# A change to a kernel

A Trainium2 kernel in Tile for eight cores. Each change is traced through the code before it is run; then its result is given, and at the end why.

## The inputs

From the reference program:

~~~python
D_MODEL = 1024
BATCH = 1
SEQ = 1024
DEPTH = 1
ATTN_HEADS = 8
ATTN_HEAD_DIM = 64
ATTN_V_DIM = 2 * ATTN_HEAD_DIM
ATTN_WIDTH = ATTN_HEADS * 2 * ATTN_HEAD_DIM
Q_BLOCK = 128
CONV_WIDTH = 512
CONV_K = 3
POOL_WINDOWS = (2, 4, 8, 16)
POOL_GROUP = 128
POOL_WIDTH = POOL_GROUP * len(POOL_WINDOWS)
N_BRANCH = 3
D_FF = -(-8 * D_MODEL // (3 * 256)) * 256
EPS = 1e-6
OFF_Q = 0
OFF_K = OFF_Q + ATTN_WIDTH
OFF_V = OFF_K + ATTN_WIDTH
OFF_CB = OFF_V + ATTN_WIDTH
OFF_CC = OFF_CB + CONV_WIDTH
OFF_CH = OFF_CC + CONV_WIDTH
OFF_POOL = OFF_CH + CONV_WIDTH
OFF_GATE = OFF_POOL + POOL_WIDTH
IN_COLS = OFF_GATE + N_BRANCH * D_MODEL
kernel_name = "hybrid_diffattn_conv_pool_gated"
_drawn_inputs = setup_float32
def setup_float32(seed: int = 0) -> dict:
    key = jax.random.key(0)
    ks = jax.random.split(key, 24)
    f32 = jnp.float32
    nrm = lambda k, shape, fan_in: jax.random.normal(k, shape, f32) * fan_in ** -0.5
    gain = lambda k, shape: 1.0 + 0.02 * jax.random.normal(k, shape, f32)
    L, D = DEPTH, D_MODEL
    return {
        "x": jax.random.normal(ks[0], (BATCH, SEQ, D), f32),
        "g_pre_mix": gain(ks[1], (L, D)),
        "w_in": nrm(ks[2], (L, D, IN_COLS), D),
        "b_gate": 0.02 * jax.random.normal(ks[3], (L, N_BRANCH * D), f32),
        "lambda_q1": 0.1 * jax.random.normal(ks[4], (L, ATTN_HEAD_DIM), f32),
        "lambda_k1": 0.1 * jax.random.normal(ks[5], (L, ATTN_HEAD_DIM), f32),
        "lambda_q2": 0.1 * jax.random.normal(ks[6], (L, ATTN_HEAD_DIM), f32),
        "lambda_k2": 0.1 * jax.random.normal(ks[7], (L, ATTN_HEAD_DIM), f32),
        "subln_g": gain(ks[8], (L, ATTN_V_DIM)),
        "w_attn_proj": nrm(ks[9], (L, ATTN_WIDTH, D), ATTN_WIDTH),
        "conv_w": nrm(ks[10], (L, CONV_K, CONV_WIDTH), CONV_K),
        "w_conv_proj": nrm(ks[11], (L, CONV_WIDTH, D), CONV_WIDTH),
        "pool_w": nrm(ks[12], (L, len(POOL_WINDOWS), POOL_GROUP, POOL_GROUP), POOL_GROUP),
        "pool_scale": 1.0 + 0.1 * jax.random.normal(ks[13], (L, POOL_WIDTH), f32),
        "w_pool_proj": nrm(ks[14], (L, POOL_WIDTH, D), POOL_WIDTH),
        "w_out": nrm(ks[15], (L, D, D), D),
        "g_post_mix": gain(ks[16], (L, D)),
        "g_pre_ffn": gain(ks[17], (L, D)),
        "w_gate_up": nrm(ks[18], (L, D, 2 * D_FF), D),
        "w_down": nrm(ks[19], (L, D_FF, D), D_FF),
        "g_post_ffn": gain(ks[20], (L, D)),
    }
def setup_float32(seed=0):
    import zlib
    import numpy as np
    out = dict(_drawn_inputs(seed))
    spreads = {}
    factors = {'b_gate': 8.0,
     'lambda_k1': 4.161,
     'lambda_q2': 4.429,
     'subln_g': 6.254,
     'g_post_mix': 3.472,
     'g_pre_ffn': 3.462,
     'g_post_ffn': 18.538,
     'pool_scale': 2.692}
    for name, (base, spread) in spreads.items():
        noise = np.random.default_rng([zlib.crc32(name.encode()), seed]).standard_normal(out[name].shape)
        drawn = base * np.exp(spread * noise) if base else spread * noise
        out[name] = __import__('jax').numpy.asarray(drawn.astype(out[name].dtype))
    for name, factor in factors.items():
        out[name] = (out[name] * factor).astype(out[name].dtype)
    return out
def setup_inputs():
    return {k: jnp.asarray(v).astype(jnp.bfloat16) for k, v in setup_float32(0).items()}
~~~

## The kernel

This version passes the check below. Parts that the changes do not touch are left out, as marked.

~~~python
import numpy as np
from concourse import mybir
import concourse.bass as bass
from concourse.libnrt import PhysicalAddress, get_dma_mask_from_physical, logical_to_physical_core_id
BF = mybir.dt.bfloat16
F32 = mybir.dt.float32
AF = mybir.ActivationFunctionType
ALU = mybir.AluOpType
AX = mybir.AxisListType
ET = mybir.EngineType
G8 = [list(range(8))]
EPS = 1e-6
NEG = -30000.0
OFF_Q, OFF_K, OFF_V = 0, 1024, 2048
OFF_CB, OFF_CC, OFF_CH, OFF_POOL, OFF_GATE = 3072, 3584, 4096, 4608, 5120
DFF = 2816
KB = 1024
PIECES = ((0, 384), (384, 256), (640, 256), (896, 128))
def input_shard_spec():
    return {}
def _bands():
    bf = mybir.dt.np(BF)
# ... lines 23 to 37 left out
def kernel(tc, ins, outs):
# ... lines 39 to 52 left out
    ):
        def bt(shape, dt, name, off):
            return big.tile(shape, dt, name=name, offset=off)
        def mt(shape, dt, name, off, **kw):
            return mix.tile(shape, dt, name=name, offset=off, **kw)
        def ps1(shape=(128, 512), dt=F32):
            return psp.tile(list(shape), dt, name="b1", tag="b1", bufs=4)
        def pso(dt=F32):
            return ps1((128, 128), dt)[:]
        def ps2():
            return psp.tile([128, 1024], F32, name="b2", tag="b2", bufs=2)
# ... lines 64 to 72 left out
        T = 144
        def ld_x(i):
            sync.dma_start(out=xs(i), in_=x_in[i * 128:(i + 1) * 128, :])
        def ld_w(dst0, n, src0, mul):
            sync.dma_start(
                out=wi[:, :, dst0:dst0 + n],
                in_=w_in[:, bass.ds(pid * mul + src0, n)].rearrange("(k p) n -> p k n", p=128),
            )
        quad = con.tile([128, 128], F32, name="quad")
        rows = con.tile([32, 128], BF, name="rows")
        R_GPRE, R_GFFN, R_PSC, R_BG, R_SUB, R_LAM = 0, 8, 16, 20, 23, 24
        pool.memset(rows[:], 0.0)
        ident = con.tile([128, 128], BF, name="ident")
        maskn = con.tile([128, 128], BF, name="maskn")
        pool.memset(ident[:], 0.0)
        pool.affine_select(out=ident[:], in_=ident[:], compare_op=ALU.not_equal, fill=1.0,
                           base=0, pattern=[[-1, 128]], channel_multiplier=1)
        ones = con.tile([128, 128], F32, name="ones")
        pool.memset(ones[:], 1.0)
        pool.memset(maskn[:], 0.0)
        pool.affine_select(out=maskn[:], in_=maskn[:], compare_op=ALU.is_ge, fill=NEG,
                           base=0, pattern=[[-1, 128]], channel_multiplier=1)
        mhalf = con.tile([128, 1], F32, name="mhalf")
        pool.memset(mhalf[:], -0.5)
        epst = con.tile([128, 1], F32, name="epst")
        pool.memset(epst[:], EPS)
        pool.memset(quad[:], 0.0)
        for k in range(-3, 4):
            pool.affine_select(out=quad[:], in_=quad[:], compare_op=ALU.not_equal, fill=1.0,
                               base=32 * k, pattern=[[-1, 128]], channel_multiplier=1)
        def row(r, src, n=1, w=128):
            sync.dma_start(out=rows[r:r + n, 0:w], in_=src)
        vec = lambda nm: ins[nm][0].rearrange("(c p) -> c p", p=128)
        ld_x(0)
        row(R_GPRE, vec("g_pre_mix"), 8)
        for i in range(1, 4):
            ld_x(i)
# ... lines 110 to 128 left out
        cwb = con.tile([128, 3, 64], BF, name="cwb")
# ... lines 130 to 132 left out
        bands = mt([128, 8, 128], BF, "bands", 23 * KB)
        sync.dma_start(out=bands[:], in_=btab[bass.ds(pid, 1), :, :, :].rearrange("o p a b -> (o p) a b"))
        xown = con.tile([128, 1024], BF, name="xown")
        gpm = con.tile([128, 1024], BF, name="gpm")
        gpf = con.tile([128, 256], BF, name="gpf")
# ... lines 138 to 150 left out
        def ld_gu(t, b):
            n = min(512, DFF - b * 512)
            for u in range(2):
                sync.dma_start(out=t[:, :, u, :n],
                               in_=wgu[:, u * DFF + b * 512:u * DFF + b * 512 + n].rearrange("(k p) n -> p k n", p=128))
        ld_gu(guf[0], 0)
        def rstd_of(dst, ss):
            pool.tensor_scalar(out=dst, in0=ss, scalar1=EPS, scalar2=None, op0=ALU.add)
            pool.tensor_tensor(out=dst, in0=dst, in1=mhalf[:].to_broadcast(list(dst.shape)), op=ALU.pow)
        cols = con.tile([128, 32], F32, name="cols")
# ... lines 161 to 163 left out
        bgh = con.tile([128, 3], F32, name="bgh")
        subs = con.tile([128, 1], F32, name="subs")
        nlam = con.tile([128, 1], F32, name="nlam")
        gprec = con.tile([128, 8], F32, name="gprec")
        def warm(cnt, one=False):
            p = ps1() if one else ps2()
            for n in range(cnt):
                pe.matmul(p[:, 0:128], ident[:], maskn[:], start=True, stop=True)
        def small_g():
            p = psp.tile([128, 2048], BF, name="b2", tag="b2", bufs=2)
            pe.transpose(p[:, 0:8], rows[0:8, :], ident[0:8, 0:8])
            dve.tensor_copy(out=gprec[:], in_=p[:, 0:8])
        lp = con.tile([64, 2], F32, name="lp")
        def small_rest():
            p = ps1((128, 32), BF)
            pe.transpose(p[:], rows[:], ident[0:32, 0:32])
            dve.tensor_copy(out=cols[:], in_=p[:])
            for j in range(2):
                pool.tensor_tensor(out=lp[:, j:j + 1], in0=cols[0:64, R_LAM + 2 * j:R_LAM + 2 * j + 1],
                                   in1=cols[0:64, R_LAM + 2 * j + 1:R_LAM + 2 * j + 2], op=ALU.mult)
        def small_lam():
            p = ps1((128, 2))
            pe.matmul(p[:], ones[0:64, :], lp[:], start=True, stop=True)
            lexp = con.tile([128, 2], F32, name="lexp")
            act.activation(out=lexp[:], in_=p[:], func=AF.Exp)
            dve.scalar_tensor_tensor(out=nlam[:], in0=lexp[:, 1:2], scalar=-0.2, in1=lexp[:, 0:1], op0=ALU.add, op1=ALU.subtract)
            dve.tensor_scalar(out=subs[:], in0=cols[:, R_SUB:R_SUB + 1], scalar1=0.8, scalar2=None, op0=ALU.mult)
            dve.tensor_scalar(out=bgh[:], in0=cols[:, R_BG:R_BG + 3], scalar1=0.5, scalar2=None, op0=ALU.mult)
        xss = con.tile([128, 8], F32, name="xss")
        xr = con.tile([128, 8], F32, name="xr")
        Rb = bt([128, 512], F32, "Rb", 4 * KB)
        dg = bt([128, 8, 128], BF, "dg", 6 * KB)
        xhl = con.tile([128, 8], F32, name="xhl")
        xhb = con.tile([128, 4], BF, name="xhb")
        onesb = con.tile([128, 128], BF, name="onesb")
        pool.memset(onesb[:], 1.0)
        def junk_of(eng, w=1024):
            n = "ja" if eng is act else "jd"
            return tmp.tile([128, 1024], BF, name=n, tag=n, bufs=1)[:, :w]
        def sq(i, eng):
            junk = junk_of(eng)
            if eng is act:
                act.activation(out=junk, in_=xs(i), func=AF.Square, scale=1.0 / 32, accum_out=xss[:, i:i + 1])
            else:
                dve.scalar_tensor_tensor(out=junk, in0=xs(i), scalar=1.0 / 1024, in1=xs(i),
                                         op0=ALU.mult, op1=ALU.mult, accum_out=xss[:, i:i + 1])
        def rs4(h):
            s = slice(4 * h, 4 * h + 4)
            rstd_of(xr[:, s], xss[:, s])
        def xfirst():
            pts = [ps1((128, 1024), BF) for _ in range(4)]
            for i in range(4):
                for c in range(8):
                    pe.transpose(pts[c // 2][:, (c % 2) * 512 + i * 128:(c % 2) * 512 + (i + 1) * 128], xs(i)[:, c * 128:(c + 1) * 128], ident[:])
                sq(i, dve if i % 2 else act)
            rs4(0)
            for c in (0, 4, 1, 5, 2, 6, 3, 7):
                src = pts[c // 2][:, (c % 2) * 512:(c % 2) * 512 + 512]
                if c < 4:
                    dve.tensor_scalar(out=xT[:, c, 0:512], in0=src, scalar1=gprec[:, c:c + 1], scalar2=None, op0=ALU.mult)
                else:
                    act.activation(out=xT[:, c, 0:512], in_=src, func=AF.Copy, scale=gprec[:, c:c + 1])
        def rmm():
            dve.tensor_copy(out=xhb[:], in_=xr[:, 0:4])
            for i in range(4):
                dve.tensor_scalar(out=dg[:, i, :], in0=ident[:], scalar1=xr[:, i:i + 1], scalar2=None, op0=ALU.mult)
            dve.tensor_tensor(out=xhl[:, 0:4], in0=xr[:, 0:4], in1=xhb[:], op=ALU.subtract)
            for i in range(4):
                dve.tensor_scalar(out=dg[:, 4 + i, :], in0=ident[:], scalar1=xhl[:, i:i + 1], scalar2=None, op0=ALU.mult)
            p = ps1()
            for i in range(2):
                pe.matmul(p[:], onesb[:], dg[:, 4 * i:4 * i + 4, :].rearrange("p a b -> p (a b)"), start=(i == 0), stop=(i == 1))
            act.copy(out=Rb[:], in_=p[:])
        def xnorm1():
            rs4(1)
        def xscale1():
            act.activation(out=xs(7), in_=xs(7), func=AF.Copy, scale=xr[:, 7:8])
            for i in range(4, 7):
                dve.tensor_scalar(out=xs(i), in0=xs(i), scalar1=xr[:, i:i + 1], scalar2=None, op0=ALU.mult)
        def xtrans1(c0, c1):
            for c in range(c0, c1, 2):
                pt = ps1((128, 1024), BF)
                for cc_ in range(2):
                    for j in range(4):
                        pe.transpose(pt[:, (4 * cc_ + j) * 128:(4 * cc_ + j + 1) * 128], xsh[1][:, j, (c + cc_) * 128:(c + cc_ + 1) * 128], ident[:])
                for cc_ in range(2):
                    d = xT[:, c + cc_, 512:1024]
                    sr = pt[:, cc_ * 512:(cc_ + 1) * 512]
                    if c % 4 == 0:
                        dve.tensor_scalar(out=d, in0=sr, scalar1=gprec[:, c + cc_:c + cc_ + 1], scalar2=None, op0=ALU.mult)
                    else:
                        act.activation(out=d, in_=sr, func=AF.Copy, scale=gprec[:, c + cc_:c + cc_ + 1])
        qT = bt([128, 1024], BF, "qT", (T + 0) * KB)
        kT = bt([128, 1024], BF, "kT", (T + 2) * KB)
        V = bt([128, 8, 128], BF, "V", (T + 4) * KB)
        def proj_T(col, h):
            p = ps1()
            for n, k in enumerate((0, 4, 1, 5, 2, 6, 3, 7)):
                pe.matmul(p[:], wi[:, k, col:col + 128], xT[:, k, h * 512:(h + 1) * 512], start=(n == 0), stop=(n == 7))
            return p
        def qk(h, col, dst):
            p = proj_T(col, h)
            d = dst[:, h * 512:(h + 1) * 512]
            if h == 0:
                return lambda: dve.scalar_tensor_tensor(out=d, in0=p[:], scalar=1.0 if col else 0.125, in1=Rb[:], op0=ALU.mult, op1=ALU.mult)
            if col:
                dve.tensor_copy(out=d, in_=p[:])
            else:
                act.activation(out=d, in_=p[:], func=AF.Copy, scale=0.125)
        def v_(h):
            p = ps1()
            for j in range(4):
                s = 4 * h + j
                for k in range(8):
                    pe.matmul(p[:, j * 128:(j + 1) * 128], xT[:, k, s * 128:(s + 1) * 128], wi[:, k, 256:384],
                              start=(k == 0), stop=(k == 7))
            if h:
                act.copy(out=V[:, 4:8, :], in_=p[:].rearrange("p (a b) -> p a b", a=4))
                return
            def evac():
                for j in range(4):
                    act.activation(out=V[:, j, :], in_=p[:, j * 128:(j + 1) * 128], func=AF.Copy, scale=xr[:, j:j + 1])
            return evac
        GP = bt([128, 8, 128], BF, "GP", 0)
        Uc = bt([128, 8, 64], F32, "Uc", 2 * KB)
        UW = bt([128, 3, 8, 64], BF, "UW", 8 * KB)
        cps = bt([128, 8, 128], BF, "cps", 11 * KB)
        ucs = []
        def uc():
            for f in ucs:
                f()
            ucs.clear()
        def cp(h, b, two=False, late=False):
            p = ps2()[:, 0:512] if two else ps1()
            for j in range(2):
                s = 4 * h + 2 * b + j
                for k in range(8):
                    pe.matmul(p[:, j * 256:(j + 1) * 256], xT[:, k, s * 128:(s + 1) * 128], wi[:, k, 384:640],
                              start=(k == 0), stop=(k == 7))
            hc = tmp.tile([128, 2, 64], F32, name="hc")
            s0 = 4 * h + 2 * b
            pv = p[:].rearrange("p (a b) -> p a b", a=2)
            if h:
                act.copy(out=GP[:, s0:s0 + 2, :], in_=pv[:, :, 0:128])
                act.copy(out=hc[:], in_=pv[:, :, 192:256])
                dve.tensor_tensor(out=Uc[:, s0:s0 + 2, :], in0=pv[:, :, 128:192], in1=hc[:], op=ALU.mult)
            else:
                for j in range(2):
                    r = xr[:, s0 + j:s0 + j + 1]
                    act.activation(out=GP[:, s0 + j, :], in_=pv[:, j, 0:128], func=AF.Copy, scale=r)
                    act.activation(out=hc[:, j, :], in_=pv[:, j, 192:256], func=AF.Copy, scale=r)
                def umul():
                    for j in range(2):
                        r = xr[:, s0 + j:s0 + j + 1]
                        dve.scalar_tensor_tensor(out=Uc[:, s0 + j, :], in0=pv[:, j, 128:192], scalar=r, in1=hc[:, j, :],
                                                 op0=ALU.mult, op1=ALU.mult)
                ucs.append(umul)
                if not late:
                    uc()
        def taps():
            for j in range(3):
                pool.tensor_tensor(out=UW[:, j], in0=Uc[:], in1=cwb[:, j:j + 1, :].to_broadcast([128, 8, 64]), op=ALU.mult)
        def convpool():
            f = lambda t: t.rearrange("p a b -> p (a b)")
            p = ps1()
            pe.matmul(p[:], ident[:], f(UW[:, 2]), start=True, stop=False)
            pe.matmul(p[:], bands[:, 0, :], f(UW[:, 1]), start=False, stop=False)
            pe.matmul(p[:], bands[:, 1, :], f(UW[:, 0]), start=False, stop=False)
            pe.matmul(p[:, 64:], bands[:, 2, :], f(UW[:, 1, 0:7]), start=False, stop=False)
            pe.matmul(p[:, 64:], bands[:, 3, :], f(UW[:, 0, 0:7]), start=False, stop=True)
            dve.tensor_tensor(out=cps[:, :, 0:64], in0=p[:].rearrange("p (a b) -> p a b", a=8), in1=GP[:, :, 0:64], op=ALU.mult)
            p = ps1()
            pe.matmul(p[:, 0:64], bands[:, 6, :], GP[:, 0, 64:128], start=True, stop=False)
            pe.matmul(p[:, 0:64], bands[:, 7, :], GP[:, 0, 64:128], start=False, stop=True)
            p3 = p[:].rearrange("p (a b) -> p a b", a=8)
            pe.matmul(p3[:, 1:8, :], bands[:, 4, :], GP[:, 1:8, 64:128], start=True, stop=False)
            pe.matmul(p3[:, 1:8, :], bands[:, 5, :], GP[:, 0:7, 64:128], start=False, stop=True)
            act.copy(out=cps[:, :, 64:128], in_=p3)
        ats = bt([128, 8, 128], BF, "ats", (T + 14) * KB)
        atr = mt([128, 8, 128], BF, "atr", 13 * KB)
        cpr = mt([128, 2, 512], BF, "cpr", 15 * KB)
        gts = mt([128, 3, 8, 128], BF, "gts", 0)
        gt2 = mt([128, 8, 2, 128], BF, "gt2", 17 * KB)
        gta = mt([128, 8, 128], BF, "gta", 21 * KB)
        def gate(h, g):
            p = proj_T(640 + g * 128, h)
            t = tmp.tile([128, 512], F32, name="gt", tag="f32s", bufs=2)
            if h == 0:
                dve.tensor_tensor(out=t[:], in0=p[:], in1=Rb[:], op=ALU.mult)
            act.activation(out=t[:], in_=p[:] if h else t[:], func=AF.Tanh, scale=0.5, bias=bgh[:, g:g + 1])
            fins.append(lambda: dve.tensor_scalar(out=gts[:, g, 4 * h:4 * h + 4, :].rearrange("p a b -> p (a b)"), in0=t[:],
                                                  scalar1=0.5, scalar2=0.5, op0=ALU.mult, op1=ALU.add))
        fins = []
        def fin():
            for f in fins:
                f()
            fins.clear()
        st_ = {}
        def S(i):
            W = (i + 1) * 128
            if i < 4:
                s = ps2()
                sc = [s[:, 0:W], s[:, 512:512 + W]]
            else:
                sc = [ps2()[:, 0:W] for _ in range(2)]
            for c in range(2):
                for n0 in range(0, W, 512):
                    n = min(512, W - n0)
                    pe.matmul(sc[c][:, n0:n0 + n], qT[c * 64:(c + 1) * 64, i * 128:W], kT[c * 64:(c + 1) * 64, n0:n0 + n],
                              start=True, stop=(n0 + n < W))
            for c in range(2):
                pe.matmul(sc[c][:, i * 128:W], ident[:], maskn[:], start=False, stop=True)
            nm = tmp.tile([128, 2], F32, name="nm")
            ll = tmp.tile([128, 2], F32, name="ll")
            if i < 4:
                dve.tensor_reduce(out=nm[:], in_=s[:].rearrange("p (c w) -> p c w", c=2)[:, :, 0:W], axis=AX.X, op=ALU.max, negate=True)
            Ps = []
            for c in range(2):
                if i >= 4:
                    dve.tensor_reduce(out=nm[:, c:c + 1], in_=sc[c], axis=AX.X, op=ALU.max, negate=True)
                P = big.tile([128, 1024], BF, name=f"P{c}", tag=f"P{c}", offset=(T + 6 + 4 * c) * KB, bufs=2)
                act.activation(out=P[:, :W], in_=sc[c], func=AF.Exp, bias=nm[:, c:c + 1], accum_out=ll[:, c:c + 1])
                Ps.append(P)
            st_[i] = (Ps, ll)
        def DD(i):
            Ps, ll = st_[i]
            W = (i + 1) * 128
            rr = tmp.tile([128, 1], F32, name="rr")
            dve.reciprocal(out=rr[:], in_=ll[:, 1:2])
            cf = tmp.tile([128, 1], F32, name="cf")
            dve.tensor_scalar(out=cf[:], in0=ll[:, 0:1], scalar1=rr[:], scalar2=nlam[:], op0=ALU.mult, op1=ALU.mult)
            dve.scalar_tensor_tensor(out=Ps[0][:, :W], in0=Ps[1][:, :W], scalar=cf[:], in1=Ps[0][:, :W], op0=ALU.mult, op1=ALU.add)
            le = tmp.tile([128, 1], F32, name="le", tag="le", bufs=4)
            pool.tensor_scalar(out=le[:], in0=ll[:, 0:1], scalar1=ll[:, 0:1], scalar2=EPS, op0=ALU.mult, op1=ALU.mult)
            st_[i] = (Ps[0], le)
        def PT(i):
            Pd, le = st_[i]
            PTt = mix.tile([128, 8, 128], BF, name="PT", tag="PT", offset=6 * KB, bufs=2)
            st_[i] = (PTt, le)
            p = ps1((128, 1024), BF)
            for j in range(i + 1):
                pe.transpose(p[:, j * 128:(j + 1) * 128], Pd[:, j * 128:(j + 1) * 128], ident[:])
            d = PTt[:].rearrange("p a b -> p (a b)")
            W = (i + 1) * 128
            if i in (2, 5):
                act.copy(out=d[:, :W], in_=p[:, :W])
            else:
                dve.tensor_copy(out=d[:, :W], in_=p[:, :W])
        def PV(i):
            PTt, le = st_[i]
            o = pso()
            for j in range(i + 1):
                pe.matmul(o, PTt[:, j, :], V[:, j, :], start=(j == 0), stop=(j == i))
            oj = tmp.tile([128, 128], F32, name="oj")
            oc = tmp.tile([128, 128], F32, name="oc")
            dve.tensor_copy(out=oc[:], in_=o)
            os_ = tmp.tile([128, 1], F32, name="os")
            orr = tmp.tile([128, 1], F32, name="orr")
            act.activation(out=oj[:], in_=oc[:], func=AF.Square, scale=float(128 ** -0.5), accum_out=os_[:])
            pool.tensor_tensor(out=orr[:], in0=os_[:], in1=le[:], op=ALU.add)
            pool.tensor_tensor(out=orr[:], in0=orr[:], in1=mhalf[:], op=ALU.pow)
            st_[i] = (oc[:], orr)
        def yn(i):
            o, orr = st_[i]
            y = tmp.tile([128, 128], BF, name="y")
            dve.tensor_scalar(out=y[:], in0=o, scalar1=orr[:], scalar2=None, op0=ALU.mult)
            st_[i] = y
        def Y(i):
            yt = pso(BF)
            pe.transpose(yt, st_[i][:], ident[:])
            act.activation(out=ats[:, i, :], in_=yt, func=AF.Copy, scale=subs[:])
        st = con.tile([128, 16], F32, name="st")
# ... lines 436 to 441 left out
        mT = mt([128, 8, 128], BF, "mT", 4 * KB)
        def projD(wt, yt, nk, use, two=False, hs=(0, 1)):
            for h in hs:
                p = ps2()[:, 0:512] if two else ps1()
                for d in range(4):
                    for k in range(nk):
                        pe.matmul(p[:, d * 128:(d + 1) * 128], wt[:, k, (4 * h + d) * 128:(4 * h + d + 1) * 128], yt[:, k, :],
                                  start=(k == 0), stop=(k == nk - 1))
                use(h, p)
        def cptrans_a():
            for dst, lo in ((pp2, 64), (cc2, 0)):
                p = ps1((128, 512), BF)
                for j in range(4):
                    pe.transpose(p[:, j * 128:(j + 1) * 128], cpr[:, lo // 64, j * 128:(j + 1) * 128], ident[:])
                if lo:
                    act.copy(out=dst[:].rearrange("p a b -> p (a b)"), in_=p[:])
                else:
                    dve.tensor_copy(out=dst[:].rearrange("p a b -> p (a b)"), in_=p[:])
        def cptrans_b():
            p = ps1()
            for g in range(4):
                pe.matmul(p[:, g * 128:(g + 1) * 128], poolw[:, g, :], pp2[:, g, :], start=True, stop=True)
            dve.tensor_tensor(out=pq[:], in0=v3(p[:]), in1=psc.rearrange("p (a o) -> p a o", o=1).to_broadcast([128, 4, 128]), op=ALU.mult)
        def cproj(h, two=False):
            lates = []
            def use(h, p):
                late = lambda: mul(h, p)
                lates.append(late) if two else late()
            def mul(h, p):
                dve.tensor_tensor(out=v3(m1[:])[:, 4 * h:4 * h + 4], in0=v3(p[:]), in1=gt2[:, 4 * h:4 + 4 * h, 0, :], op=ALU.mult)
            projD(wcp, cc2, 4, use, two, hs=(h,))
            return lates[0] if two else None
        def pproj(h):
            def use(h, p):
                sl = slice(512 * h, 512 * h + 512)
                dve.tensor_tensor(out=v3(m2[:])[:, 4 * h:4 * h + 4], in0=v3(p[:]), in1=gt2[:, 4 * h:4 + 4 * h, 1, :], op=ALU.mult)
                pool.tensor_tensor(out=m1[:, sl], in0=m1[:, sl], in1=m2[:, sl], op=ALU.add)
            projD(wpp, pq, 4, use, hs=(h,))
        with tc.collective(replica_groups=G8, shared_outs=[cpr[:], atr[:], gt2[:], gta[:]], sems=4) as cc:
# ... lines 481 to 491 left out
            v_(0)()
            S(0); S(1); sq(7, dve); small_lam(); xnorm1(); DD(0); DD(1)
            cp(0, 0, late=True); xscale1(); cp(0, 1, True, late=True); PT(0); uc(); PT(1); xtrans1(0, 4); PV(0)
            xtrans1(4, 8); S(2); PV(1); yn(0); DD(2); qk(1, 0, qT); Y(0)
            act.activation(out=junk_of(act), in_=xown[:], func=AF.Square, scale=1.0 / 32, accum_out=st[:, 0:1])
            S(3); yn(1); qk(1, 128, kT); PT(2); DD(3); v_(1); Y(1); PV(2)
            S(7); yn(2); cp(1, 0); PT(3); cp(1, 1); taps(); DD(7); Y(2); PV(3)
            S(6); yn(3); gate(0, 1); PT(7); DD(6); fin(); convpool(); Y(3); PV(7)
            inc = cc.remote_dma_broadcast_einops(cpr[:].rearrange("p t (r c) -> p t r c", r=8), cps[:].rearrange("p s (t c) -> p s t c", t=2),
                                                 remote_sem=cc.sems[0], rearrange="R p S t c -> S p t R c")
            cc.wait_inc(cc.sems[0], inc, acquire=[cpr[:]])
            act.copy(out=guf[1][0:1, 0, 0, 0:1], in_=cps[0:1, 7, 64:65])
            for b in (1, 2):
                ld_gu(guf[b], b)
            S(5); yn(7); gate(0, 2); PT(6); DD(5); gate(1, 1); Y(7); PV(6)
            S(4); yn(6); fin(); gate(1, 2); PT(5); DD(4); gate(0, 0); Y(6); PV(5)
            PT(4); fin()
            inc = cc.remote_dma_broadcast_einops(gt2[:], gts[:, 1:3], remote_sem=cc.sems[3], rearrange="R p g S c -> S p R g c")
            cc.wait_inc(cc.sems[3], inc, acquire=[gt2[:]])
            yn(5); cptrans_a(); gate(1, 0); PV(4); cptrans_b(); fin(); Y(5)
            lates = [cproj(0, True), cproj(1, True)]
            yn(4); Y(4)
            gul = [bt([128, 8, 2, 512 if b < 2 else 256], BF, f"gu{3 + b}", 16 * b * KB) for b in range(3)]
            act.copy(out=gul[0][0:1, 0, 0, 0:1], in_=ats[0:1, 4, 0:1])
            inc = cc.remote_dma_broadcast_einops(atr[:], ats[:], remote_sem=cc.sems[1], rearrange="R p S c -> S p R c")
            cc.wait_inc(cc.sems[1], inc, acquire=[atr[:]])
            inc = cc.remote_dma_broadcast_einops(gta[:], gts[:, 0], remote_sem=cc.sems[2], rearrange="R p S c -> S p R c")
            cc.wait_inc(cc.sems[2], inc, acquire=[gta[:]])
            for f in lates:
                f()
# ... lines 522 to 525 left out
        gus = guf + gul
        wd = [bt([128, 4, 1024], BF, f"wd{k}", (48 + 8 * k) * KB) for k in (2, 3, 0, 1)]
        wd.append(bt([128, 4, 1024], BF, "wd4", 80 * KB))
        wd.append(bt([128, 2, 1024], BF, "wd5", 88 * KB))
        for k in range(6):
            n = 4 if k < 5 else 2
            sync.dma_start(out=wd[k][:], in_=ins["w_down"][0][k * 512:k * 512 + n * 128, :].rearrange("(k p) n -> p k n", p=128))
        def use(h, p):
            for q in range(2):
                g = slice(4 * h + 2 * q, 4 * h + 2 * q + 2)
                dve.tensor_tensor(out=v3(m2[:])[:, g], in0=v3(p)[:, 2 * q:2 * q + 2], in1=gta[:, g, :], op=ALU.mult)
            for q in range(2):
                s = slice(512 * h + 256 * q, 512 * h + 256 * q + 256)
                g = slice(4 * h + 2 * q, 4 * h + 2 * q + 2)
                dve.tensor_tensor(out=mT[:, g, :].rearrange("p a b -> p (a b)"), in0=m1[:, s], in1=m2[:, s], op=ALU.add)
        projD(wap, atr, 8, use, True, hs=(0,))
        projD(wap, atr, 8, use, True, hs=(1,))
        mg = mt([128, 1024], BF, "mg", 10 * KB)
        hT = mt([128, 8, 128], BF, "hT", 8 * KB)
        sx = con.tile([128, 3, 5], F32, name="sx")
        pool.memset(sx[:], 0.0)
        pool.memset(sx[:, 0, 0:1], EPS)
        sm = con.tile([128, 4], F32, name="sm")
# ... lines 549 to 552 left out
        NP = len(PIECES)
        wops = [None] * NP
        two = (True, False, True, True)
        def wout(n, k0=0, k1=8):
            lo, w = PIECES[n]
            if k0 == 0:
                wops[n] = ps2()[:, 0:512] if two[n] else ps1()
            for k in range(k0, k1):
                pe.matmul(wops[n][:, :w], mT[:, k, :], wo[:, k, lo:lo + w], start=(k == 0), stop=(k == 7))
        def wsq(n):
            lo, w = PIECES[n]
            act.activation(out=junk_of(act, w), in_=wops[n][:, :w], func=AF.Square, scale=1.0 / 32, accum_out=sx[:, 0, n + 1:n + 2])
        def wmg(n):
            lo, w = PIECES[n]
            dve.tensor_tensor(out=mg[:, lo:lo + w], in0=wops[n][:, :w], in1=gpm[:, lo:lo + w], op=ALU.mult)
        def wxg(n):
            lo, w = PIECES[n]
            s = slice(lo, lo + w)
            dve.scalar_tensor_tensor(out=junk_of(dve, w), in0=mg[:, s], scalar=2.0 / 1024, in1=xown[:, s], op0=ALU.mult, op1=ALU.mult,
                                     accum_out=sx[:, 2, n + 1:n + 2])
        def wsm(n):
            lo, w = PIECES[n]
            act.activation(out=junk_of(act, w), in_=mg[:, lo:lo + w], func=AF.Square, scale=1.0 / 32, accum_out=sx[:, 1, n + 1:n + 2])
        pool.tensor_scalar(out=st[:, 0:1], in0=st[:, 0:1], scalar1=EPS, scalar2=None, op0=ALU.add)
        wout(0, 0, 4)
        wout(1, 0, 4)
# ... lines 579 to 582 left out
        wout(2)
        wxg(0)
        wsq(2)
        dve.tensor_reduce(out=sm[:, 0:1], in_=sx[:, 0, 0:4], axis=AX.X, op=ALU.add)
        wmg(2)
        wout(3)
        hps = [ps1((128, 256)) for _ in range(4)]
        hp = lambda c: hps[c // 2][:, (c % 2) * 128:(c % 2) * 128 + 128]
        for c in range(8):
            pe.matmul(hp(c), xown[:, c * 128:(c + 1) * 128], ident[:], start=(c % 2 == 0), stop=False)
        wsq(3)
        pool.tensor_tensor(out=st[:, 1:2], in0=sm[:, 0:1], in1=sx[:, 0, 4:5], op=ALU.add)
        pool.tensor_tensor(out=st[:, 2:3], in0=st[:, 1:2], in1=mhalf[:], op=ALU.pow)
        r1 = st[:, 2:3]
        wmg(3)
        for n in range(4):
            wsm(n)
        wxg(1); wxg(2)
        dve.reciprocal(out=st[:, 3:4], in_=st[:, 1:2])
        warm(4)
        dve.tensor_scalar(out=D1[:], in0=ident[:], scalar1=r1, scalar2=None, op0=ALU.mult)
        for c in range(8):
            pe.matmul(hp(c), mg[:, c * 128:(c + 1) * 128], D1[:], start=False, stop=(c % 2 == 1))
        for c in range(0, 8, 2):
            pt = hps[c // 2]
            if c % 4 == 0:
                for j in range(2):
                    act.activation(out=hT[:, c + j, :], in_=pt[:, j * 128:(j + 1) * 128], func=AF.Copy, scale=gffn[:, c + j:c + j + 1])
            else:
                dve.tensor_tensor(out=hT[:, c:c + 2, :], in0=v3(pt[:]), op=ALU.mult,
                                  in1=gffn[:, c:c + 2].rearrange("p (a o) -> p a o", o=1).to_broadcast([128, 2, 128]))
        wxg(3)
        dve.tensor_reduce(out=sm[:, 1:3], in_=sx[:, 1:3, :], axis=AX.X, op=ALU.add)
        dve.tensor_scalar(out=st[:, 5:6], in0=sm[:, 1:2], scalar1=st[:, 3:4], scalar2=st[:, 0:1], op0=ALU.mult, op1=ALU.add)
        dve.tensor_scalar(out=st[:, 6:7], in0=sm[:, 2:3], scalar1=r1, scalar2=st[:, 5:6], op0=ALU.mult, op1=ALU.add)
        pool.tensor_tensor(out=st[:, 4:5], in0=st[:, 6:7], in1=mhalf[:], op=ALU.pow)
        r2 = st[:, 4:5]
        dve.tensor_scalar(out=dr[:], in0=ident[:], scalar1=r2, scalar2=None, op0=ALU.mult)
        xm4 = mt([128, 4, 256], F32, "xm4", 23 * KB)
        def resid(n):
            g, q = n // 4, n % 4
            gs, qs = slice(g * 32, (g + 1) * 32), slice(q * 256, (q + 1) * 256)
            dve.scalar_tensor_tensor(out=xm4[q * 32:(q + 1) * 32, g, :], in0=mg[gs, qs], scalar=r1[gs], in1=xown[gs, qs], op0=ALU.mult, op1=ALU.add)
        hf = mt([128, 22, 128], BF, "hf", 17 * KB)
        for b in range(6):
            nb = 4 if b < 5 else 2
            pgu = []
            rh = hTn if b else hT
            for u in range(2):
                p = ps2() if u else ps1()
                for j in range(nb):
                    if b == 0 and u and j == 1:
                        pr = ps1()
                        pe.matmul(pr[:, 0:128], ones[:], dr[:], start=True, stop=True)
                        act.copy(out=R2[:], in_=pr[:, 0:128])
                        R8 = R2[:].rearrange("p (o b) -> p o b", o=1).to_broadcast([128, 8, 128])
                        pool.tensor_tensor(out=hTn[:, 5:8, :], in0=hT[:, 5:8, :], in1=R8[:, 5:8, :], op=ALU.mult)
                        dve.tensor_tensor(out=hTn[:, 0:5, :], in0=hT[:, 0:5, :], in1=R8[:, 0:5, :], op=ALU.mult)
                    for k in range(8):
                        pe.matmul(p[:, j * 128:(j + 1) * 128], gus[b][:, k, u, j * 128:(j + 1) * 128], rh[:, k, :],
                                  start=(k == 0), stop=(k == 7))
                pgu.append(p)
            n = nb * 128
            t = tmp.tile([128, 512], F32, name="ft", tag="f32s", bufs=2)
            gin = pgu[0][:, :n]
            if b == 0:
                rb4 = R2[:].rearrange("p (o b) -> p o b", o=1).to_broadcast([128, 4, 128])
                gin = mt([128, 512], F32, "g0", 0)[:]
                dve.tensor_tensor(out=v3(gin), in0=v3(pgu[0][:, :n]), in1=rb4, op=ALU.mult)
            act.activation(out=t[:, :n], in_=gin, func=AF.Tanh, scale=0.5)
            t2 = tmp.tile([128, 512], F32, name="ft2", tag="f32s", bufs=2)
            dve.scalar_tensor_tensor(out=t2[:, :n], in0=t[:, :n], scalar=1.0, in1=gin, op0=ALU.add, op1=ALU.mult)
            if b == 0:
                dve.tensor_tensor(out=v3(t2[:]), in0=v3(t2[:]), in1=rb4, op=ALU.mult)
            dve.scalar_tensor_tensor(out=hf[:, 4 * b:4 * b + nb, :].rearrange("p a b -> p (a b)"), in0=t2[:, :n], scalar=0.5,
                                     in1=pgu[1][:, :n], op0=ALU.mult, op1=ALU.mult)
            for r in range(3 * b, min(16, 3 * b + 3)):
                resid(r)
        fg = mt([128, 4, 256], F32, "fg", 0)
        ob = mt([128, 4, 256], BF, "ob", 4 * KB)
        ss = con.tile([128, 8], F32, name="ss")
        oall = [bt([128, 8, 256], BF, f"oall{g}", (96 + 4 * g) * KB) for g in range(4)]
        oview = out[0].rearrange("(r g s) (q c) -> g q s r c", r=8, g=4, q=4)
        def norm_a(g):
            sg = ps2()
            pe.matmul(sg[:, 0:1], quad[:], ss[:, g:g + 1], start=True, stop=True)
            act.activation(out=ss[:, 4 + g:5 + g], in_=sg[:, 0:1], func=AF.Sqrt, bias=epst[:])
            dve.reciprocal(out=ss[:, 4 + g:5 + g], in_=ss[:, 4 + g:5 + g])
            dve.scalar_tensor_tensor(out=ob[:, g, :], in0=fg[:, g, :], scalar=ss[:, 4 + g:5 + g], in1=xm4[:, g, :], op0=ALU.mult, op1=ALU.add)
        def send(cc, g):
            for arm in tc.SwitchCoreId([ET.Pool, ET.SP], n=128):
                first = arm.logical - arm.logical % 8
                phys = [logical_to_physical_core_id(first + r, 0, trn_type="TRN2") for r in range(8)]
                masks = [get_dma_mask_from_physical(p, phys[0]) for p in phys]
                rank = arm.logical % 8
                root = PhysicalAddress.from_phys(phys[0])
                cc.remote_dma(oall[g][:, rank, :], ob[:, g, :], remote_sem=cc.sems[g],
                              pid=root.pnc, routing_id=root.rid, dma_engine_mask=masks[rank])
                if rank == 0:
                    cc.wait_inc(cc.sems[g], sum(bin(m).count("1") for m in masks), acquire=[oall[g][:]])
                    for q in range(4):
                        sync.dma_start(out=oview[g, q], in_=oall[g][q * 32:(q + 1) * 32, :, :])
        with tc.collective(replica_groups=G8, shared_outs=[o[:] for o in oall], sems=4) as cc:
            for g in range(4):
                p = ps1()
                for f in range(22):
                    for q in range(4):
                        pe.matmul(p[q * 32:(q + 1) * 32, 0:256], hf[:, f, g * 32:(g + 1) * 32], wd[f // 4][:, f % 4, q * 256:(q + 1) * 256],
                                  start=(f == 0), stop=(f == 21))
                    if g and f == 7:
                        norm_a(g - 1)
                        send(cc, g - 1)
                act.activation(out=junk_of(act, 256), in_=p[:, 0:256], func=AF.Square, scale=1.0 / 32, accum_out=ss[:, g:g + 1])
                dve.tensor_tensor(out=fg[:, g, :], in0=p[:, 0:256], in1=gpf[:], op=ALU.mult)
            norm_a(3)
            send(cc, 3)
~~~

## The check

Each version is built for the chip and then run in the instruction-level simulator with its race detector on. The run must end, and the outputs must be finite and agree with the reference within bounds. A version can fail by a data race, a semaphore race, a deadlock, NaN or inf, wrong values, a read of memory that it has not written, or a refusal by the build. The simulator fills memory that was never written with NaN and refuses most reads of bytes that still belong to an earlier tile. Tile gives a tile its slot at its first write; tiles of one tag take their slots in the order in which the code first writes them, while other ready work may be reordered; a deadlock over slots is found when the kernel is built.

## Change 1, to the kernel above

~~~diff
--- before.py
+++ after.py
@@ -242,7 +242,7 @@
                 dve.tensor_scalar(out=xs(i), in0=xs(i), scalar1=xr[:, i:i + 1], scalar2=None, op0=ALU.mult)
         def xtrans1(c0, c1):
             for c in range(c0, c1, 2):
-                pt = ps1((128, 1024), BF)
+                pt = ps1((128, 1024), BF) if c < 6 else psp.tile([128, 2048], BF, name="b2", tag="b2", bufs=2)
                 for cc_ in range(2):
                     for j in range(4):
                         pe.transpose(pt[:, (4 * cc_ + j) * 128:(4 * cc_ + j + 1) * 128], xsh[1][:, j, (c + cc_) * 128:(c + cc_ + 1) * 128], ident[:])
@@ -256,8 +256,8 @@
         qT = bt([128, 1024], BF, "qT", (T + 0) * KB)
         kT = bt([128, 1024], BF, "kT", (T + 2) * KB)
         V = bt([128, 8, 128], BF, "V", (T + 4) * KB)
-        def proj_T(col, h):
-            p = ps1()
+        def proj_T(col, h, two=False):
+            p = ps2()[:, 0:512] if two else ps1()
             for n, k in enumerate((0, 4, 1, 5, 2, 6, 3, 7)):
                 pe.matmul(p[:], wi[:, k, col:col + 128], xT[:, k, h * 512:(h + 1) * 512], start=(n == 0), stop=(n == 7))
             return p
@@ -326,33 +326,35 @@
         def convpool():
             f = lambda t: t.rearrange("p a b -> p (a b)")
             p = ps1()
+            pe.matmul(p[:, 0:64], bands[:, 6, :], GP[:, 0, 64:128], start=True, stop=False)
+            pe.matmul(p[:, 0:64], bands[:, 7, :], GP[:, 0, 64:128], start=False, stop=True)
+            p3 = p[:].rearrange("p (a b) -> p a b", a=8)
+            pe.matmul(p3[:, 1:8, :], bands[:, 4, :], GP[:, 1:8, 64:128], start=True, stop=False)
+            pe.matmul(p3[:, 1:8, :], bands[:, 5, :], GP[:, 0:7, 64:128], start=False, stop=True)
+            act.copy(out=cps[:, :, 64:128], in_=p3)
+            p = ps1()
             pe.matmul(p[:], ident[:], f(UW[:, 2]), start=True, stop=False)
             pe.matmul(p[:], bands[:, 0, :], f(UW[:, 1]), start=False, stop=False)
             pe.matmul(p[:], bands[:, 1, :], f(UW[:, 0]), start=False, stop=False)
             pe.matmul(p[:, 64:], bands[:, 2, :], f(UW[:, 1, 0:7]), start=False, stop=False)
             pe.matmul(p[:, 64:], bands[:, 3, :], f(UW[:, 0, 0:7]), start=False, stop=True)
             dve.tensor_tensor(out=cps[:, :, 0:64], in0=p[:].rearrange("p (a b) -> p a b", a=8), in1=GP[:, :, 0:64], op=ALU.mult)
-            p = ps1()
-            pe.matmul(p[:, 0:64], bands[:, 6, :], GP[:, 0, 64:128], start=True, stop=False)
-            pe.matmul(p[:, 0:64], bands[:, 7, :], GP[:, 0, 64:128], start=False, stop=True)
-            p3 = p[:].rearrange("p (a b) -> p a b", a=8)
-            pe.matmul(p3[:, 1:8, :], bands[:, 4, :], GP[:, 1:8, 64:128], start=True, stop=False)
-            pe.matmul(p3[:, 1:8, :], bands[:, 5, :], GP[:, 0:7, 64:128], start=False, stop=True)
-            act.copy(out=cps[:, :, 64:128], in_=p3)
         ats = bt([128, 8, 128], BF, "ats", (T + 14) * KB)
         atr = mt([128, 8, 128], BF, "atr", 13 * KB)
         cpr = mt([128, 2, 512], BF, "cpr", 15 * KB)
         gts = mt([128, 3, 8, 128], BF, "gts", 0)
         gt2 = mt([128, 8, 2, 128], BF, "gt2", 17 * KB)
         gta = mt([128, 8, 128], BF, "gta", 21 * KB)
-        def gate(h, g):
-            p = proj_T(640 + g * 128, h)
-            t = tmp.tile([128, 512], F32, name="gt", tag="f32s", bufs=2)
-            if h == 0:
-                dve.tensor_tensor(out=t[:], in0=p[:], in1=Rb[:], op=ALU.mult)
-            act.activation(out=t[:], in_=p[:] if h else t[:], func=AF.Tanh, scale=0.5, bias=bgh[:, g:g + 1])
-            fins.append(lambda: dve.tensor_scalar(out=gts[:, g, 4 * h:4 * h + 4, :].rearrange("p a b -> p (a b)"), in0=t[:],
-                                                  scalar1=0.5, scalar2=0.5, op0=ALU.mult, op1=ALU.add))
+        def gate(h, g, two=False, late=False):
+            p = proj_T(640 + g * 128, h, two)
+            def ev():
+                t = tmp.tile([128, 512], F32, name="gt", tag="f32s", bufs=2)
+                if h == 0:
+                    dve.tensor_tensor(out=t[:], in0=p[:], in1=Rb[:], op=ALU.mult)
+                act.activation(out=t[:], in_=p[:] if h else t[:], func=AF.Tanh, scale=0.5, bias=bgh[:, g:g + 1])
+                fins.append(lambda: dve.tensor_scalar(out=gts[:, g, 4 * h:4 * h + 4, :].rearrange("p a b -> p (a b)"), in0=t[:],
+                                                      scalar1=0.5, scalar2=0.5, op0=ALU.mult, op1=ALU.add))
+            return ev if late else ev()
         fins = []
         def fin():
             for f in fins:
@@ -371,8 +373,10 @@
                     n = min(512, W - n0)
                     pe.matmul(sc[c][:, n0:n0 + n], qT[c * 64:(c + 1) * 64, i * 128:W], kT[c * 64:(c + 1) * 64, n0:n0 + n],
                               start=True, stop=(n0 + n < W))
-            for c in range(2):
-                pe.matmul(sc[c][:, i * 128:W], ident[:], maskn[:], start=False, stop=True)
+            for e in range(2):
+                for c in range(2):
+                    r = slice((c ^ e) * 64, (c ^ e) * 64 + 64)
+                    pe.matmul(sc[c][:, i * 128:W], ident[r, :], maskn[r, :], start=False, stop=(e == 1))
             nm = tmp.tile([128, 2], F32, name="nm")
             ll = tmp.tile([128, 2], F32, name="ll")
             if i < 4:
@@ -496,7 +500,7 @@
             act.activation(out=junk_of(act), in_=xown[:], func=AF.Square, scale=1.0 / 32, accum_out=st[:, 0:1])
             S(3); yn(1); qk(1, 128, kT); PT(2); DD(3); v_(1); Y(1); PV(2)
             S(7); yn(2); cp(1, 0); PT(3); cp(1, 1); taps(); DD(7); Y(2); PV(3)
-            S(6); yn(3); gate(0, 1); PT(7); DD(6); fin(); convpool(); Y(3); PV(7)
+            S(6); yn(3); g = gate(0, 1, late=True); PT(7); g(); DD(6); fin(); convpool(); Y(3); PV(7)
             inc = cc.remote_dma_broadcast_einops(cpr[:].rearrange("p t (r c) -> p t r c", r=8), cps[:].rearrange("p s (t c) -> p s t c", t=2),
                                                  remote_sem=cc.sems[0], rearrange="R p S t c -> S p t R c")
             cc.wait_inc(cc.sems[0], inc, acquire=[cpr[:]])
@@ -508,7 +512,7 @@
             PT(4); fin()
             inc = cc.remote_dma_broadcast_einops(gt2[:], gts[:, 1:3], remote_sem=cc.sems[3], rearrange="R p g S c -> S p R g c")
             cc.wait_inc(cc.sems[3], inc, acquire=[gt2[:]])
-            yn(5); cptrans_a(); gate(1, 0); PV(4); cptrans_b(); fin(); Y(5)
+            yn(5); cptrans_a(); gate(1, 0, True); PV(4); cptrans_b(); fin(); Y(5)
             lates = [cproj(0, True), cproj(1, True)]
             yn(4); Y(4)
             gul = [bt([128, 8, 2, 512 if b < 2 else 256], BF, f"gu{3 + b}", 16 * b * KB) for b in range(3)]
@@ -596,8 +600,9 @@
         r1 = st[:, 2:3]
         wmg(3)
         for n in range(4):
-            wsm(n)
-        wxg(1); wxg(2)
+            if n < 3:
+                wsm(n)
+        wxg(1)
         dve.reciprocal(out=st[:, 3:4], in_=st[:, 1:2])
         warm(4)
         dve.tensor_scalar(out=D1[:], in0=ident[:], scalar1=r1, scalar2=None, op0=ALU.mult)
@@ -611,6 +616,8 @@
             else:
                 dve.tensor_tensor(out=hT[:, c:c + 2, :], in0=v3(pt[:]), op=ALU.mult,
                                   in1=gffn[:, c:c + 2].rearrange("p (a o) -> p a o", o=1).to_broadcast([128, 2, 128]))
+        wsm(3)
+        wxg(2)
         wxg(3)
         dve.tensor_reduce(out=sm[:, 1:3], in_=sx[:, 1:3, :], axis=AX.X, op=ALU.add)
         dve.tensor_scalar(out=st[:, 5:6], in0=sm[:, 1:2], scalar1=st[:, 3:4], scalar2=st[:, 0:1], op0=ALU.mult, op1=ALU.add)
@@ -660,15 +667,16 @@
                 resid(r)
         fg = mt([128, 4, 256], F32, "fg", 0)
         ob = mt([128, 4, 256], BF, "ob", 4 * KB)
-        ss = con.tile([128, 8], F32, name="ss")
+        ss = con.tile([128, 9], F32, name="ss")
         oall = [bt([128, 8, 256], BF, f"oall{g}", (96 + 4 * g) * KB) for g in range(4)]
         oview = out[0].rearrange("(r g s) (q c) -> g q s r c", r=8, g=4, q=4)
         def norm_a(g):
             sg = ps2()
-            pe.matmul(sg[:, 0:1], quad[:], ss[:, g:g + 1], start=True, stop=True)
-            act.activation(out=ss[:, 4 + g:5 + g], in_=sg[:, 0:1], func=AF.Sqrt, bias=epst[:])
-            dve.reciprocal(out=ss[:, 4 + g:5 + g], in_=ss[:, 4 + g:5 + g])
-            dve.scalar_tensor_tensor(out=ob[:, g, :], in0=fg[:, g, :], scalar=ss[:, 4 + g:5 + g], in1=xm4[:, g, :], op0=ALU.mult, op1=ALU.add)
+            for e in range(2 if g == 3 else 1):
+                pe.matmul(sg[:, 0:1], quad[:], ss[:, g + e:g + e + 1], start=(e == 0), stop=(g < 3 or e == 1))
+            act.activation(out=ss[:, 5 + g:6 + g], in_=sg[:, 0:1], func=AF.Sqrt, bias=epst[:])
+            dve.reciprocal(out=ss[:, 5 + g:6 + g], in_=ss[:, 5 + g:6 + g])
+            dve.scalar_tensor_tensor(out=ob[:, g, :], in0=fg[:, g, :], scalar=ss[:, 5 + g:6 + g], in1=xm4[:, g, :], op0=ALU.mult, op1=ALU.add)
         def send(cc, g):
             for arm in tc.SwitchCoreId([ET.Pool, ET.SP], n=128):
                 first = arm.logical - arm.logical % 8
@@ -684,15 +692,20 @@
                         sync.dma_start(out=oview[g, q], in_=oall[g][q * 32:(q + 1) * 32, :, :])
         with tc.collective(replica_groups=G8, shared_outs=[o[:] for o in oall], sems=4) as cc:
             for g in range(4):
-                p = ps1()
-                for f in range(22):
-                    for q in range(4):
-                        pe.matmul(p[q * 32:(q + 1) * 32, 0:256], hf[:, f, g * 32:(g + 1) * 32], wd[f // 4][:, f % 4, q * 256:(q + 1) * 256],
-                                  start=(f == 0), stop=(f == 21))
-                    if g and f == 7:
-                        norm_a(g - 1)
-                        send(cc, g - 1)
-                act.activation(out=junk_of(act, 256), in_=p[:, 0:256], func=AF.Square, scale=1.0 / 32, accum_out=ss[:, g:g + 1])
-                dve.tensor_tensor(out=fg[:, g, :], in0=p[:, 0:256], in1=gpf[:], op=ALU.mult)
+                nh = 2 if g == 3 else 1
+                w = 256 // nh
+                for e in range(nh):
+                    p = ps1()
+                    for f in range(22):
+                        for q in range(4):
+                            c0 = q * 256 + e * w
+                            pe.matmul(p[q * 32:(q + 1) * 32, 0:w], hf[:, f, g * 32:(g + 1) * 32], wd[f // 4][:, f % 4, c0:c0 + w],
+                                      start=(f == 0), stop=(f == 21))
+                        if g and e == 0 and f == 7 * nh:
+                            norm_a(g - 1)
+                            send(cc, g - 1)
+                    sl = slice(e * w, e * w + w)
+                    act.activation(out=junk_of(act, w), in_=p[:, 0:w], func=AF.Square, scale=1.0 / 32, accum_out=ss[:, g + e:g + e + 1])
+                    dve.tensor_tensor(out=fg[:, g, sl], in0=p[:, 0:w], in1=gpf[:, sl], op=ALU.mult)
             norm_a(3)
             send(cc, 3)
~~~

### Trace

1. The hunks, in order.
 - `xtrans1`: the pair c=6 takes a "b2" tile instead of "b1".
 - `proj_T`: optional "b2" output.
 - `convpool`: the pool half is issued before the conv half.
 - `gate`: evacuation in `ev`, optionally late, optionally "b2".
 - `S`: each mask matmul becomes two 64-row matmuls.
 - Schedule lines: `gate(0, 1, late=True)` and `gate(1, 0, True)`.
 - `wsm(3)` and `wxg(2)` move later.
 - `ss` grows to 9 columns; `norm_a` indices shift; group 3 sums two columns.
 - Final loop: group 3 runs as two 128-column halves.

2. `xtrans1`. The new tile is 2048 bf16, 4096 bytes, the size of `ps2()` (1024 F32). The transposes fill columns 0 to 1023 and the copies read `pt[:, 0:512]` and `pt[:, 512:1024]`, all written. Could a held "b2" block it? The late `cp(0, 1, True, late=True)` holds one until `uc()`, which is issued before `xtrans1(0, 4)`. Both slots therefore drain, and `S(2)` comes after c=6 has been evacuated.

3. `convpool`. In each bank the first write has `start=True`. In the pool half, columns 0:64 finish both matmuls before the second `start=True`, which clears bits and not data, as the Trainium skill's PSUM page states. Columns 64:512 then overwrite and add. ScalarE writes `cps[:, :, 64:128]`, VectorE writes `[:, :, 0:64]`; both precede the broadcast in the code, so Tile's dependencies cover its read. The marker `in_=cps[0:1, 7, 64:65]` reads a byte that `act.copy` writes. The definition of `guf` is left out, so what else the marker ordered cannot be formed from the print.

4. `gate` late. `p` holds one of four "b1" slots over `PT(7)`, which takes a second and evacuates itself. `g()` then allocates `t`, appends to `fins`, and the following `fin()` empties the list. Does the outer name `g` disturb the closure? `ev` uses `gate`'s own parameter `g`, and later users bind their own. The tag "f32s" has two slots: one tile here, then two before each of the next two `fin()` calls, then one. That fits.

5. `gate(1, 0, True)`. The "b2" tile follows `S(4)`, whose two tiles end with the Exp reads. Its Tanh is issued at once. Then `cproj(0, True)` and `cproj(1, True)` take "b2" tiles, released by `lates`; the second waits at most for that Tanh. The Tanh needs `bgh` and an "f32s" slot freed by an earlier `fin()`. No cycle forms.

6. `S`, arithmetic. With e=0, c=0 uses rows 0:64 and c=1 rows 64:128; with e=1 they swap. Rows 0:64 of `ident` and `maskn` give mask rows 0 to 63 and zeros elsewhere; the other half gives the rest. The sum is the old mask. `start=False` adds onto bits set by the QK matmul, and `stop` is on the second half. Values are right, and both operands start at partition 0 or both at 64.

7. `S`, banks. For i=0, `s` spans two banks: `sc[0]` in the first, `sc[1]` in the second. The writes to bank one are QK c=0 from `qT[0:64]`, then e=0 from rows 0:64, then e=1 from rows 64:128. Bank two receives rows 64:128 twice, then rows 0:64. For i=3 the target is columns 384:512 of those banks; for i=7 each `sc[c]` has its own tile, with the mask in columns 896:1024, second bank. In every trip one bank × all four quadrants is therefore written from two 64-row tiles. Before the change, the two QK row tiles had separate banks, and the mask used all 128 rows.

8. What orders e=0 c=0 (row tile 0, N=128) against e=1 c=0 (row tile 64, same 128 columns)? They are both TensorE instructions, with no reader between, so Tile adds only queue order. The Trainium skill's PSUM page says different row tiles may not access one bank at the same time, that software must synchronise them, and that such writes raise the collision error or give silently wrong sums.

9. Could the interleaving close it? e=0 c=1 also runs on row tile 64, so e=1 c=0 must stream behind it, and e=0 c=0 was issued before both. The Trainium skill's TensorE page reports matmuls starting and ending in program order, so with equal N=128 the earlier write has probably left the array. The same holds for bank two: e=1 c=1 is issued after e=1 c=0, which queued behind e=0 c=1. That is a timing argument; no semaphore or dependency separates the pair. A detector that looks for ordering sees none, while one that looks for overlap in time may see nothing. The suspicion stays open toward a bank conflict.

10. `wsm(3)` writes `sx[:, 1, 4]` and `wxg(2)` writes `sx[:, 2, 3]`; both precede `dve.tensor_reduce(out=sm[:, 1:3], ...)`, and `mg` is complete after `wmg(3)`. The reduce sees the same five terms.

11. `ss`. Squares use columns 0 to 4 (group 3: 3 and 4), results 5 to 8, so nothing overlaps. `norm_a(3)` runs e=0 with start and e=1 with stop; for g<3 the one matmul has both. Every column read has been written by `accum_out`.

12. Final loop, g=3: w=128, so c0 is q·256 and then q·256+128, up to 1024 exactly. The four q write different quadrants of one "b1" bank, column tiles rather than row tiles. `norm_a(2)` and `send(cc, 2)` fire once, at e=0, f=14. `fg[:, 3, 0:128]` and `[128:256]` are both filled before `norm_a(3)`.

13. Weighing. Slots, indices and sums hold. The one access left without an ordering line is the e=1 mask matmul into a bank last written from the other row tile, met first in `S(0)`. The forecast is a PSUM bank conflict reported as a race, with a fair chance that the interleaving keeps the writes apart in time.

Verdict before the run: it fails with a data race (chance of passing: 42 in 100).

### Result

The version failed with a data race.

~~~text
concourse.bass_interp.WorkerRaceCondition: Worker process crashed during simulation: 1 (exit code 1), 2 (exit code 1), 3 (exit code 1), 4 (exit code 1), 5 (exit code 1), 6 (exit code 1), 7 (exit code 1), 8 (exit code 1)
Worker 1 raised bass_rust.PsumBankConflict: PSUM bank conflict (core 0): PE WRITE(b2_410) and the earlier PE WRITE(b2_410) both use PSUM bank 0, partitions 0-31, and nothing orders them: the earlier instruction is PE instruction #210 and engine PE is only synchronized with PE instructions through #138. PSUM collision: two Tensor Engine matmuls from different row tiles (stationary operands at SBUF partitions 0 and 64, tiling mode 64x128) write the same PSUM bank quadrant (partitions 0-127 and 0-127) without ordering. The PE array runs different row tiles of one tiling mode concurrently; on trn2 [cut]
Prior Instruction I-413 :  PE Matmult out=[dt.float32@b2_410_set:[[1024, 128], [1, 128]]] in=[dt.bfloat16@maskn_128_set:[[128, 64], [1, 128]], dt.bfloat16@ident_127_set:[[128, 64], [1, 128]]] start_tensor_calc=False stop_tensor_calc=False tile_size=(64, 128) tile_position=(0, 0) ldweights=False  layer=timed_kernel
Current Instruction I-415 :  PE Matmult out=[dt.float32@b2_410_set:[[1024, 128], [1, 128]]] in=[dt.bfloat16@maskn_128_set+8192:[[128, 64], [1, 128]], dt.bfloat16@ident_127_set+8192:[[128, 64], [1, 128]]] start_tensor_calc=False stop_tensor_calc=True tile_size=(64, 128) tile_position=(64, 0) ldweights=False  layer=timed_kernel
Prior Instruction Traceback:
File "kernel.py", line 497, in kernel
S(0); S(1); sq(7, dve); small_lam(); xnorm1(); DD(0); DD(1)
File "kernel.py", line 379, in S
pe.matmul(sc[c][:, i * 128:W], ident[r, :], maskn[r, :], start=False, stop=(e == 1))
~~~

## Trying a fix

Step 8 found it, on step 7's banks: I-413 is `e=0, c=0` at `tile_position=(0, 0)`, I-415 `e=1, c=0` at `(64, 0)`, both into bank 0 of b2_410. The repair must give each bank's mask one matmul spanning all 128 rows, as before the change.

~~~diff
--- before.py
+++ after.py
@@ -374,8 +374,6 @@
                     pe.matmul(sc[c][:, n0:n0 + n], qT[c * 64:(c + 1) * 64, i * 128:W], kT[c * 64:(c + 1) * 64, n0:n0 + n],
                               start=True, stop=(n0 + n < W))
-            for e in range(2):
-                for c in range(2):
-                    r = slice((c ^ e) * 64, (c ^ e) * 64 + 64)
-                    pe.matmul(sc[c][:, i * 128:W], ident[r, :], maskn[r, :], start=False, stop=(e == 1))
+            for c in range(2):
+                pe.matmul(sc[c][:, i * 128:W], ident[:], maskn[:], start=False, stop=True)
             nm = tmp.tile([128, 2], F32, name="nm")
             ll = tmp.tile([128, 2], F32, name="ll")
~~~

No mask matmul runs on a 64-row tile any more, and each QK half keeps its own bank, so the reported pair is gone for every `i`. The sum is the same and no slot or space is added. The final loop uses column tiles in separate quadrants. The remaining risk is a second fault behind the first in the late `gate`, the extra "b2" uses or the halves of group 3, all of which recount cleanly. Chance of passing: 90 in 100.

The patched version passed the check.

The pass confirms that one 128-row mask matmul per bank satisfies the detector; the patched version was not run on a chip. The patch cures the conflict and gives up the split mask. The cause's "must give each bank's mask one matmul spanning all 128 rows" is too strong: two 64-row passes from the row tile of that bank's QK matmul, on copies of the operands shifted to its partitions where needed, would also keep to the rule. The other hunks passed together, none tested alone.

## Why change 1 failed

The rule that decides the case is in the message and in step 8: different row tiles of one tiling mode may not write one PSUM bank quadrant at once, and software must order them. Before the change the full 128-row mask operands kept the mask off the 64-row tiles. Such writes, when they collide on trn2, raise error 1004 at four or more columns; whether this interleaving overlaps on a chip was not run, so harm is possible, not shown.

The trace in hindsight. Steps 7 and 8 decided it, and they hold: one bank, two 64-row tiles, queue order only. The result settles step 9's doubt on the simulator's side: the check objects to missing order whatever the timing; it does not settle overlap on a chip. Recounted, the mask at i=7 covers columns 896 to 1024, and group 3 ends at column 1024. Step 3 left open what rests on the left-out definition of `guf`. The failing run stopped in `S(0)`, so it did not test the later hunks; the patched version keeps them and passed.

To carry over. When a matmul is split into partial-row operands, check that no two writes to one PSUM bank and quadrant come from different row tiles of one tiling mode, unless something beyond queue order orders them. Queue order alone does not separate different row tiles of one tiling mode in one bank and quadrant, whether the writes accumulate or not.
